# A change to a kernel

A Trainium2 kernel in raw Bass. Each change is traced through the code before it is run; then its result is given, and at the end why.

## The inputs

From the reference program:

~~~python
D_MODEL = 1024
BATCH = 1
SEQ = 512
DEPTH = 1
GRID_W = 64
CTX_LEN = 256
N_BRANCH = 3
BRANCH_WIDTH = D_MODEL // 2
POOL_WINDOWS = (2, 4, 8, 16)
POOL_GROUPS = len(POOL_WINDOWS)
POOL_GROUP_DIM = BRANCH_WIDTH // POOL_GROUPS
DIFF_HEAD_DIM = 64
DIFF_HEADS = BRANCH_WIDTH // (2 * DIFF_HEAD_DIM)
DIFF_V_DIM = 2 * DIFF_HEAD_DIM
DIFF_QK_WIDTH = DIFF_HEADS * 2 * DIFF_HEAD_DIM
DIFF_V_WIDTH = DIFF_HEADS * DIFF_V_DIM
ROPE_AXIS_FREQS = DIFF_HEAD_DIM // 4
ROPE_THETA = 10000.0
Q_BLOCK = 128
RWKV_HEAD = 64
RWKV_HEADS = BRANCH_WIDTH // RWKV_HEAD
RWKV_WIDTH = RWKV_HEADS * RWKV_HEAD
DECAY_LORA = 64
AAA_LORA = 64
GATE_LORA = 128
RWKV_SPLITS = (RWKV_WIDTH, RWKV_WIDTH, RWKV_WIDTH, 2 * DECAY_LORA, 2 * AAA_LORA, GATE_LORA)
RWKV_IN = 3 * RWKV_WIDTH + 2 * DECAY_LORA + 2 * AAA_LORA + GATE_LORA
IN_SPLITS = (BRANCH_WIDTH, DIFF_QK_WIDTH, DIFF_QK_WIDTH, DIFF_V_WIDTH, RWKV_IN, N_BRANCH * D_MODEL)
N_GROUPS = 4
EXPERTS_PER_GROUP = 8
TOP_K = 2
N_MOD = 6
def setup_inputs(seed=0):
    out = dict(first_inputs(seed))
    for name, value in second_inputs(seed + 1).items():
        if name != "x":
            out[name + "_2"] = value
    return out
def setup_inputs(seed=0):
    import zlib
    import numpy as np
    out = dict(_drawn_inputs(seed))
    spreads = {}
    factors = {'norm1_g': 3.363,
     'pool_scale': 2.903,
     'q_norm_g': 8.0,
     'k_norm_g': 8.0,
     'lambda_qk': 8.0,
     'subln_g': 5.804,
     'decay_w2': 5.369,
     'aaa_a2': 3.552,
     'k_k': 3.682,
     'k_a': 2.785,
     'gn_w': 8.0,
     'gn_b': 29.579,
     'ctx_2': 2.973,
     'ada_b_0_2': 2.799,
     'norm_mix_0_2': 8.0,
     'norm_ffn_0_2': 31.531,
     'hy_conv_b_2': 8.0,
     'hy_fb1_2': 8.0,
     'hy_fb2_2': 8.0,
     'hy_freq_2': 8.0,
     'ml_norm_g_2': 64.0,
     'ffn_conv_b_0_2': 47.89,
     'ada_b_1_2': 3.174,
     'norm_mix_1_2': 37.092,
     'norm_ffn_1_2': 47.493,
     'mla_q_norm_2': 48.463,
     'mla_kv_norm_2': 57.984,
     'ffn_conv_b_1_2': 64.0,
     'final_norm_2': 8.656,
     'norm2_g': 3.602,
     'ml_conv_w_2': 8.0,
     'ml_gate_b_2': 3.18}
    for name, (base, spread) in spreads.items():
        noise = np.random.default_rng([zlib.crc32(name.encode()), seed]).standard_normal(out[name].shape)
        drawn = base * np.exp(spread * noise) if base else spread * noise
        out[name] = jnp.asarray(drawn.astype(out[name].dtype))
    for name, factor in factors.items():
        out[name] = (out[name] * factor).astype(out[name].dtype)
    return out
~~~

## The kernel

This version passes the check below. Parts that the changes do not touch are left out, as marked.

~~~python
from contextlib import ExitStack, contextmanager
import numpy as np
import concourse.bass as bass
from concourse import mybir
ALU = mybir.AluOpType
ACT = mybir.ActivationFunctionType
F32 = mybir.dt.float32
AX = mybir.AxisListType.X
P = 128
D = 1024
KD = D // P
CTX = 256
LAT = 512
TOK = CTX + LAT
NT = TOK // P
NTC = CTX // P
# ... lines 17 to 22 left out
HD = 64
RH = 8
CH = 64
# ... lines 26 to 38 left out
def stage(nc, pool_queue=False, **names):
    sems = []
    handles = []
    for key, n in names.items():
        made = [nc.alloc_semaphore(f"{key}_{nc.next_id()}") for _ in range(n)]
# ... lines 44 to 109 left out
    at = 0
# ... lines 111 to 116 left out
def products(nc, m, jobs, xT, evac, evac_on, banks=4, kt=KD, wslots=WSLOTS, beside=None, width=512, split=False, k_chunks=1, side=(), pooled=None, whole=None, by_tile=None, early=None, late=None, own=None, filler=None, visited=None, trailing=None, kept=None):
# ... lines 118 to 397 left out
    rows = [row for row, of in enumerate(GATE_ROWS) if of[0] == i]
# ... lines 399 to 413 left out
def normed(nc, m, tiles, hT, affine, loads=None, sums=None):
# ... lines 415 to 419 left out
    with ExitStack() as ctx:
# ... lines 421 to 430 left out
        def bank(u):
# ... lines 432 to 567 left out
class HeadParts:
# ... lines 569 to 580 left out
    def made(self, h, step):
# ... lines 582 to 597 left out
def attention(nc, m, items, maps, scale, other_weight, heads=None):
# ... lines 599 to 736 left out
def load(nc, pairs):
    with stage(nc, landed=1) as (block, landed_sem):
        @block.sync
        def _(sp):
            for dst, src in pairs:
                sp.dma_start(dst[:], src).then_inc(landed_sem, 16)
            sp.wait_ge(landed_sem, 16 * len(pairs))
def opening(nc, m, a):
    first = [(m.cols, a["cols"]), (m.ident, a["ident"]), (m.lam_rows, a["rows"][:, 2 * HD:6 * HD].to_broadcast([P, 4 * HD]))]
    rows = [(x[:, t, :], a[name][t * P:(t + 1) * P, :]) for x, name, n in ((m.xc, "ctx", NTC), (m.x, "x", NTL)) for t in range(n)]
# ... lines 747 to 751 left out
    with ExitStack() as ctx:
        b = Memory()
        b.w, b.rows, b.junk = buffers(nc, ctx, w=[blocks, KD, 512], rows=[2, 512], junk=[2, D])
        with stage(nc, first=1, landed=len(rows), squared=1, w_landed=blocks, cond=1, cleared=1, made=1, copied=1, turned=1, lam=1, chain=1) as (
                block, first_sem, landed_sem, squared_sem, w_landed_sem, cond_sem, cleared_sem, made_sem, copied_sem, turned_sem, lam_sem, chain_sem):
            @block.sync
            def _(sp):
                for dst, src in first:
                    sp.dma_start(dst[:], src).then_inc(first_sem, 16)
                for f in range(blocks):
                    sp.dma_start(b.w[:, f, :, :], a["w_ada"][:, f * 512:(f + 1) * 512].rearrange("(k p) n -> p k n", p=P)).then_inc(w_landed_sem[f], 16)
                for q, (dst, src) in enumerate(rows):
                    sp.dma_start(dst, src).then_inc(landed_sem[q], 16)
                sp.wait_ge(landed_sem[len(rows) - 2], 16)
                bring_ahead(m, sp)
                for dst, src in later:
                    sp.dma_start(dst[:], src).then_inc(m.tables_sem, 16)
# ... lines 769 to 831 left out
def block_one(nc, m, a):
    with ExitStack() as outer:
# ... lines 834 to 843 left out
        rows = outer.enter_context(ExitStack())
# ... lines 845 to 857 left out
        with ExitStack() as mix:
# ... lines 859 to 863 left out
            def next_rows(sp):
                row = GATE_ROWS.index((0, 5, 0))
                for h in range(2):
                    sp.dma_start(expert_gate[64 * h:64 * (h + 1), :], m.gate_dram[row:row + 1, 512 * h:512 * (h + 1)].to_broadcast([64, 512])).then_inc(m.rows_sem, 16)
# ... lines 868 to 877 left out
class RowNorms:
    def __init__(self, nc, m):
        self.nc, self.m = nc, m
        self.squared_sem, self.summed_sem, self.rooted_sem, self.turned_sem = [
            nc.alloc_semaphore(name) for name in ("rows_squared", "rows_summed", "rows_rooted", "rows_turned")]
        heads = lambda x, t: x[:, t, :].rearrange("p (n e) -> p n e", e=HD)
        query, key = m.qk_gain[:, 0:HD], m.qk_gain[:, HD:2 * HD]
        self.rows = [(heads(m.q, t), query, t) for t in range(NTL)] + [(heads(m.k, t), key, t - NTC if t >= NTC else None) for t in range(NT)]
# ... lines 886 to 959 left out
def pool_branch(nc, m, a):
    with ExitStack() as ctx:
# ... lines 962 to 972 left out
        with stage(nc, diffed=1, copied=1, mapped=1, read=1) as (block, diffed_sem, copied_sem, mapped_sem, read_sem):
# ... lines 974 to 1005 left out
MASKS = ("below16", "rest_below", "above16", "rest_above", "above_eq", "below_eq", "above", "below")
# ... lines 1007 to 1023 left out
def rwkv_branch(nc, m, a, normed_inputs):
    m.hT_dram = nc.dram_tensor("normed_parts", [2, P, KD, TOK], F32R).ap()
    m.kept, m.back = nc.alloc_semaphore("normed_kept"), nc.alloc_semaphore("normed_back")
    with ExitStack() as ctx:
# ... lines 1028 to 1032 left out
        with ExitStack() as run:
            m.filled = nc.alloc_semaphore("rows_filled")
            m.y_dram = nc.dram_tensor("expert_rows", [TAB * SLOTS, D], F32).ap()
            m.w2, m.a2, m.kkn, m.S, m.cmask, m.cident, m.zeros = buffers(
                nc, run, w2=[512], a2=[512], kkn=[4, TOK], S=[4, 4, CH], cmask=[len(MASKS), CH], cident=[CH], zeros=[512])
            rwkv_start(nc, m, a)
            b = Memory()
            tile, flat, heads = [4, P], [512], [8, CH]
            b.sg, b.aa, b.cs, b.km, b.e_up, b.e_dn, b.e_pr, b.cf, b.at, b.bt, b.kt, b.wc = buffers(
                nc, run, sg=tile, aa=tile, cs=tile, km=tile, e_up=tile, e_dn=tile, e_pr=tile, cf=tile, at=tile, bt=tile, kt=tile, wc=[3, 4, 2])
            b.D, b.DT, b.NT, b.AKT, b.D2, b.D2T, b.D4, b.D4T, b.D8, b.TT = buffers(
                nc, run, D=heads, DT=heads, NT=heads, AKT=heads, D2=heads, D2T=heads, D4=heads, D4T=heads, D8=heads, TT=heads)
# ... lines 1045 to 1114 left out
RW_TILES = 2 * NT
RW_FIRST_LAT = 2 * NTC
def rwkv_start(nc, m, a):
    with stage(nc, landed=1, cleared=1, spread=1, chain=1) as (block, landed_sem, cleared_sem, spread_sem, chain_sem):
# ... lines 1119 to 1129 left out
        def _(dve):
# ... lines 1131 to 1133 left out
            nc.vector.tensor_tensor(m.cmask[:, :, :], m.masks[:, :, 0:CH], m.masks[:, :, CH:P], ALU.add).then_inc(cleared_sem, 1)
            nc.vector.tensor_tensor(m.cident[:, :], m.ident[:, 0:CH], m.ident[:, CH:P], ALU.add).then_inc(cleared_sem, 1)
            chain(nc.vector.tensor_tensor(m.kkn[:, :, :], m.rw[:, 4:8, :], bc(cols(m, "k_k").unsqueeze(2), TOK), ALU.mult))
# ... lines 1137 to 1140 left out
def rwkv_scan(nc, m, b):
    lat = lambda j: j >= RW_FIRST_LAT
    nth = lambda j: j - RW_FIRST_LAT + 1
    halves_of = [(p, hh, 2 * p + hh) for p in range(4) for hh in range(2)]
    C = lambda c: slice(CH * c, CH * (c + 1))
    H = lambda hh: slice(HD * hh, HD * (hh + 1))
    E = lambda g: slice(CH * g, CH * (g + 1))
    order_of = lambda j: (0, 1) if j % 2 == 0 else (1, 0)
    heads = lambda x: x.rearrange("q (g e) -> q g e", e=CH)
    by_half = lambda x: x.rearrange("q (p h) e -> q h p e", h=2)
    def span(j):
        t0 = rwkv_order(j)[1] * P
# ... lines 1153 to 1165 stand in the diff
            else:
                eng.wait_ge(y_added_sem, nth(j) - 4)
        def coef_free(eng, j):
            if nth(j) <= 4:
                eng.wait_ge(coef_copied_sem, nth(j))
            else:
                eng.wait_ge(coef_added_sem, nth(j) - 4)
        @block.sync
        def _(sp):
            view = m.y_dram.rearrange("(p f) (h n) -> p (f h) n", p=P, n=512)
            n = TAB * SLOTS // P // FILLS * (D // 512)
            for f in range(FILLS):
                sp.dma_start(view[:, f * n:(f + 1) * n, :], m.zeros[:, :].unsqueeze(1).to_broadcast([P, n, 512])).then_inc(m.filled, 16)
            sp.wait_ge(m.filled, 16 * FILLS)
        @block.tensor
        def _(pe):
            def product(bank, lhsT, rhs):
# ... lines 1183 to 1188 stand in the diff
                if j >= 1:
                    pe.wait_ge(d_new_sem, 3 * j)
                    pe.wait_ge(akt_new_sem, j)
                if j >= 1 and lat(j - 1):
                    pe.wait_ge(rb_new_sem, 2 * nth(j - 1) - 1)
                for w, x, bank in ((m.w2, 12, 6), (m.a2, 13, 7)):
                    for p in range(4):
                        mm = nc.tensor.matmul(m.ps[:, bank, p * P:(p + 1) * P], w[H(d), p * P:(p + 1) * P], m.rw[H(d), x, span(j)], start=True, stop=True)
                mm.then_inc(gates_made_sem, 1)
            def kind(lhs, rhs, at):
                for p in range(4):
                    for c in range(2):
                        for hh in range(2):
                            mm = nc.tensor.matmul(m.ps[C(c), 6 + hh, at * 256 + p * CH:at * 256 + (p + 1) * CH], lhs[H(hh), p, C(c)], rhs[H(hh), p, C(c)], start=True, stop=True)
                return mm
            def k12(j):
                pe.wait_ge(rows_new_sem, 3 * (j + 1))
# ... lines 1206 to 1211 left out
            def k34(j):
                pe.wait_ge(d_new_sem, 3 * (j + 1))
                last = kind(b.kt, b.at, 0)
                if lat(j):
                    pe.wait_ge(rt_new_sem, nth(j))
                    last = kind(b.bt, b.rt[j % 2], 1)
                last.then_inc(k34_made_sem, 1)
            def k5(j):
                pe.wait_ge(akt_new_sem, j + 1)
                pe.wait_ge(rb_new_sem, 2 * nth(j) - 1)
                pe.wait_ge(gated_sem, 8 * min(j + 2, RW_TILES))
                kind(b.kt, b.rt[j % 2], 0).then_inc(k5_made_sem, 1)
            def turn(x, bank):
                for p in range(4):
                    mm = nc.tensor.transpose(m.ps[:, bank, p * P:(p + 1) * P], x[:, p, :], m.ident)
                mm.then_inc(turned_sem, 1)
            def rows_turn(j):
                if lat(j):
                    pe.wait_ge(rb_new_sem, 2 * nth(j))
                else:
                    pe.wait_ge(akt_new_sem, j + 1)
# ... lines 1233 to 1235 left out
            def rest_turn(j):
                t = rwkv_order(j)[1]
                pe.wait_ge(rows_copied_sem, 3 * j + 1)
                turn(b.kt, 6)
                pe.wait_ge(akt_new_sem, j + 1)
                pe.wait_ge(rows_copied_sem, 3 * j + 2)
                for p, hh, g in halves_of:
                    for c in range(2):
# ... lines 1244 to 1250 stand in the diff
                elif j >= 1:
                    pe.wait_ge(gt_new_sem, j)
                for g in range(8):
                    for c in range(2):
                        mm = nc.tensor.matmul(m.ps[C(c), 3 + g // 4, (g % 4) * P:(g % 4 + 1) * P], b.TT[C(c), g, :], b.ZA[C(c), g, :], start=True, stop=True)
                    if g % 4 == 3:
                        mm.then_inc(ua_made_sem, 1)
            def gq(j, phase):
# ... lines 1259 to 1262 left out
                for p, hh, g in halves_of:
                    c = phase
                    mm = nc.tensor.matmul(m.ps[H(hh), 3, c * 256 + p * CH:c * 256 + (p + 1) * CH], b.UA[C(c), g, CH:P], b.bt_rows[j % 2][C(c), E(g)], start=True, stop=True)
                    if lat(j):
                        c = 1 - phase
                        mm = nc.tensor.matmul(m.ps[H(hh), 4, c * 256 + p * CH:c * 256 + (p + 1) * CH], b.UA[C(c), g, CH:P], b.RBT[j % 2][C(c), g, :], start=True, stop=True)
                mm.then_inc(gq_made_sem if phase else gq_begun_sem, 1)
            def carry_rows(j, i):
# ... lines 1271 to 1273 left out
                if 2 * j + i:
                    pe.wait_ge(s_new_sem, 2 * j + i)
                for p, hh, g in halves_of:
                    nc.tensor.matmul(m.ps[H(hh), 5, p * CH:(p + 1) * CH], b.kt_rows[j % 2][C(c), E(g)], m.v_rows[C(c), t, E(g)], start=(p == 0), stop=False)
# ... lines 1278 to 1280 left out
            def carry_state(j, i):
                d, c = j % 2, order_of(j)[i]
                pe.wait_ge(gt_new_sem, j + 1)
                pe.wait_ge(carried_sem, 2 * j + i + 1)
                for p, hh, g in halves_of:
                    mm = nc.tensor.matmul(m.ps[H(hh), 5, p * CH:(p + 1) * CH], b.GT[H(hh), c, p, :], m.S[H(hh), 2 * d + i, p, :], start=False, stop=(p == 3))
                mm.then_inc(s_made_sem, 1)
            def y_inner(j):
                t = rwkv_order(j)[1]
                pe.wait_ge(gt_new_sem, j + 1)
                pe.wait_ge(qt_new_sem, nth(j))
                pe.wait_ge(rb_new_sem, 2 * nth(j))
                for p, hh, g in halves_of:
                    for c in range(2):
                        nc.tensor.matmul(m.ps[C(c), 3 + hh, p * CH:(p + 1) * CH], b.RKT[j % 2][C(c), g, :], m.v_rows[C(c), t, E(g)], start=(p == 0), stop=False)
                for p, hh, g in halves_of:
                    for c in range(2):
                        mm = nc.tensor.matmul(m.ps[C(c), 3 + hh, p * CH:(p + 1) * CH], b.RBT[j % 2][C(c), g, :], b.UA[C(c), g, 0:CH], start=False, stop=False)
                mm.then_inc(y_begun_sem, 1)
            def y_state(j, i):
# ... lines 1301 to 1303 left out
                for p, hh, g in halves_of:
                    mm = nc.tensor.matmul(m.ps[C(c), 3 + hh, p * CH:(p + 1) * CH], b.QT[H(hh), c, p, :], m.S[H(hh), 2 * d + i, p, :], start=False, stop=(p == 3))
                if i:
                    mm.then_inc(y_made_sem, 1)
            def coef(j):
                pe.wait_ge(bonus_sem, 2 * nth(j))
                for p in range(4):
                    mm = nc.tensor.matmul(m.ps[0:RH, 2, 0:P], m.headsum[:, p, :], b.cf[:, p, :], start=(p == 0), stop=(p == 3))
                mm.then_inc(coef_made_sem, 1)
# ... lines 1313 to 1371 stand in the diff
                        coef(j + 1)
                if last:
                    if lat(j - 1):
# ... lines 1375 to 1382 stand in the diff
                    carry_state(j - 1, 1)
# ... lines 1384 to 1400 stand in the diff
                if j >= 1:
                    act.wait_ge(rows_new_sem, 3 * j)
                for name, dst, bank in (("w0", b.sg, 6), ("a0", b.aa, 7)):
                    for p in range(4):
                        nc.scalar.activation(dst[:, p, :], m.ps[:, bank, p * P:(p + 1) * P], ACT.Sigmoid, bias=cols(m, name)[:, 4 * d + p:4 * d + p + 1]).then_inc(gated_sem, 1)
            def exps(j):
                act.wait_ge(run_sem, j + 1)
                if j >= 1:
                    act.wait_ge(rows_new_sem, 3 * j)
                    act.wait_ge(wc_new_sem, j)
                    if lat(j - 1):
                        act.wait_ge(rt_new_sem, nth(j - 1))
                nc.scalar.activation(b.e_up[:, :, :], b.cs[:, :, :], ACT.Exp, scale=DECAY_C).then_inc(exps_made_sem, 1)
                act.wait_ge(pre_sem, j + 1)
                nc.scalar.activation(b.e_pr[:, :, :], b.sg[:, :, :], ACT.Exp, scale=-DECAY_C).then_inc(exps_made_sem, 1)
                nc.scalar.activation(b.e_dn[:, :, :], b.cs[:, :, :], ACT.Exp, scale=-DECAY_C).then_inc(exps_made_sem, 1)
            gates(0)
            for j in range(-1, RW_TILES + 1):
                now, last, new = 0 <= j < RW_TILES, j >= 1, j + 1 < RW_TILES
                if now:
                    copy_result(j, 1, b.D2, 0)
                    copy_result(j, 2, b.D2T, 1)
                if last:
                    for q in range(2):
                        act.wait_ge(ua_made_sem, 2 * (j - 1) + q + 1)
                        nc.scalar.copy(b.UA[:, 4 * q:4 * q + 4, :].rearrange("q g e -> q (g e)"), m.ps[:, 3 + q, :]).then_inc(ua_copied_sem, 1)
                if now:
                    act.wait_ge(turned_sem, 3 * j + 1)
                    nc.scalar.copy(b.ZA[:, :, CH:P], heads(m.ps[:, 6, :])).then_inc(rows_copied_sem, 1)
# ... lines 1430 to 1437 stand in the diff
                if now:
                    act.wait_ge(turned_sem, 3 * j + 3)
# ... lines 1440 to 1450 stand in the diff
                    nc.scalar.copy(m.coef[0:RH, t * P - CTX:t * P - CTX + P], m.ps[0:RH, 2, 0:P]).then_inc(coef_copied_sem, 1)
                if j + 2 < RW_TILES:
                    gates(j + 2)
                if last and lat(j - 1) and nth(j - 1) <= 4:
                    t = rwkv_order(j - 1)[1]
                    act.wait_ge(y_made_sem, nth(j - 1))
# ... lines 1457 to 1469 stand in the diff
            col = lambda name: bc(cols(m, name)[:, 0:4].unsqueeze(2), P)
            cmask = lambda name: m.cmask[:, MASKS.index(name), :].unsqueeze(1).unsqueeze(1).to_broadcast([P, 2, 4, CH])
            cident = lambda n: m.cident[:, :].unsqueeze(1).to_broadcast([P, n, CH])
            def decays(j):
                d, t = rwkv_order(j)
                dve.wait_ge(gated_sem, 8 * (j + 1))
                flat = lambda x: x[:, :, :].rearrange("p n e -> p (n e)")
# ... lines 1477 to 1479 left out
                nc.vector.tensor_tensor_scan(cs, restart, sg, 0.0, ALU.mult, ALU.add).then_inc(run_sem, 1)
                dve.wait_ge(run_sem, j + 1)
                nc.vector.tensor_tensor(b.sg[:, :, :], b.cs[:, :, :], b.sg[:, :, :], ALU.subtract).then_inc(pre_sem, 1)
            def keys(j):
                k = m.rw[:, 4:8, span(j)]
                if j > RW_FIRST_LAT:
# ... lines 1486 to 1489 left out
            def scaled(j):
                d, t = rwkv_order(j)
                end = 0 if d else CH - 1
# ... lines 1493 to 1495 left out
                nc.vector.scalar_tensor_tensor(b.at[:, :, :], m.kkn[:, :, span(j)], -1.0, b.e_pr[:, :, :], ALU.mult, ALU.mult).then_inc(rows_new_sem, 1)
                nc.vector.tensor_tensor(b.bt[:, :, :], b.aa[:, :, :], b.e_up[:, :, :], ALU.mult).then_inc(rows_new_sem, 1)
                nc.vector.tensor_tensor(b.kt[:, :, :], b.km[:, :, :], b.e_up[:, :, :], ALU.mult).then_inc(rows_new_sem, 1)
                nc.vector.tensor_copy(b.wc[:, j % 3, :, :], b.e_dn[:, :, :].rearrange("p n (c e) -> p n c e", e=CH)[:, :, :, end]).then_inc(wc_new_sem, 1)
            def scaled_r(j):
                if nth(j) > 2:
                    dve.wait_ge(qt_new_sem, nth(j - 2))
                nc.vector.tensor_tensor(b.rt[j % 2][:, :, :], m.rw[:, 0:4, span(j)], b.e_dn[:, :, :], ALU.mult).then_inc(rt_new_sem, 1)
            def masked(dst, at, name):
                src = m.ps[:, 6:8, at * 256:(at + 1) * 256].rearrange("q h (p e) -> q h p e", e=CH)
                return nc.vector.tensor_tensor(by_half(dst[:, :, :]), src, cmask(name), ALU.mult)
            def masks_d(j):
                lo, up = ("below", "above") if j % 2 == 0 else ("above", "below")
                dve.wait_ge(k12_made_sem, j + 1)
                masked(b.D, 0, lo + "16").then_inc(d_new_sem, 1)
                masked(b.DT, 1, up + "16").then_inc(d_new_sem, 1)
                if j:
                    dve.wait_ge(inv_made_sem, 14 * (j - 1) + 11)
                masked(b.NT, 1, "rest_" + up).then_inc(d_new_sem, 1)
                dve.wait_ge(d_new_sem, 3 * j + 2)
                nc.vector.tensor_tensor(b.ET[j % 2][:, :, :], b.DT[:, :, :], cident(8), ALU.add).then_inc(et_new_sem, 1)
            def masks_k(j):
                up = "above" if j % 2 == 0 else "below"
                dve.wait_ge(k34_made_sem, j + 1)
                masked(b.AKT, 0, up).then_inc(akt_new_sem, 1)
                if lat(j):
                    masked(b.RBT[j % 2], 1, up + "_eq").then_inc(rb_new_sem, 1)
            def masks_r(j):
# ... lines 1524 to 1532 stand in the diff
                dve.wait_ge(wc_new_sem, j + 1)
# ... lines 1534 to 1557 stand in the diff
                    if lat(j - 1):
# ... lines 1559 to 1575 stand in the diff
                    t = rwkv_order(j + 1)[1]
                    c = m.coef[0:RH, t * P - CTX:t * P - CTX + P]
                    dve.wait_ge(coef_made_sem, nth(j + 1))
# ... lines 1579 to 1586 stand in the diff
                    dve.wait_ge(y_made_sem, nth(j - 1))
                    dve.wait_ge(y_copied_sem, 4)
                    nc.vector.tensor_tensor(y, y, m.ps[:, 3:5, 0:256].rearrange("q h (p e) -> q h p e", e=HD), ALU.add).then_inc(y_added_sem, 1)
def rwkv_result(nc, m, a):
    with ExitStack() as ctx:
        b = Memory()
        b.mean, b.ss, b.root, b.rstd, b.sq, b.g2, b.t = buffers(
            nc, ctx, mean=[NTL * RH, 1], ss=[NTL * RH], root=[NTL * RH], rstd=[NTL * RH, 1], sq=[NTL * RH, HD], g2=[512], t=[KB, LAT])
# ... lines 1595 to 1623 left out
        with stage(nc, made=1, chain=1) as (block, made_sem, chain_sem):
# ... lines 1625 to 1713 left out
def route(nc, m, a, e):
    T = NTL
    with ExitStack() as ctx:
# ... lines 1717 to 1721 left out
        with stage(nc, logits=1, expd=1, masked=1, ranked=1, bent=1, rows_turned=1, rows_led=1, rows_read=1, chain=1) as (
# ... lines 1723 to 1752 left out
            def _(act):
                def lead(t):
                    act.wait_ge(rows_turned_sem, t + 1)
                    nc.scalar.copy(e.rows[0][:, t, :, :], turned(t)).then_inc(rows_led_sem, 1)
# ... lines 1757 to 1764 left out
            def _(dve):
# ... lines 1766 to 1782 left out
                v.tensor_tensor(b.e4[:, :, :], b.lg[:, :, :], bc(b.top[:, :].unsqueeze(2), N_GRP), ALU.subtract).then_inc(bent_sem, 1)
# ... lines 1784 to 1825 left out
def experts(nc, m, a, e):
    with ExitStack() as ctx:
# ... lines 1828 to 1833 left out
        with stage(nc, spreading=1, spread=1, turned=1, x_copied=1, g_made=1, u_made=1, silu=1, h_new=1, h_turned=1,
# ... lines 1835 to 1856 left out
            def _(pe):
# ... lines 1858 to 1869 left out
                with pe.Fori(0, pairs(pe)) as it:
                    pe.wait_ge(x_copied_sem, it + 1)
                    for u in range(2):
                        i = 2 * it + u
                        S = slice(SLOTS * u, SLOTS * (u + 1))
                        for w, bank, landed, made in ((wg, 2, g_in_sem, g_made_sem), (wu, 3, u_in_sem, u_made_sem)):
# ... lines 1876 to 1880 left out
                            mm.then_inc(made, 1)
# ... lines 1882 to 1901 left out
            def _(act):
                act.sem_inc(stored_sem[0], 32)
                act.sem_inc(stored_sem[1], 32)
                def copy_x(i):
                    act.wait_ge(turned_sem, i + 1)
                    act.wait_ge(u_made_sem, 2 * i + 2)
                    nc.scalar.copy(b.xT[:, :, :].rearrange("p k e -> p (k e)"), m.ps[:, 0:2, :].rearrange("p a b -> p (a b)")).then_inc(x_copied_sem, 1)
                copy_x(0)
                n = pairs(act)
                with act.Fori(0, n) as it:
                    for u in range(2):
# ... lines 1913 to 1916 left out
                        nc.scalar.copy(b.hT[:, :, :].rearrange("p k e -> p (k e)"), m.ps[:, 4, half(u)]).then_inc(h_copied_sem, 1)
# ... lines 1918 to 1926 left out
            def _(dve):
                ids = e.place_id[:, :].unsqueeze(1).to_broadcast([P, NTL, P])
                def spread_pair(pair):
                    for j, dst in enumerate((b.first, b.second)):
                        nc.vector.tensor_tensor(dst[:, :, :], ids, bc(e.place[:, j, :].unsqueeze(2), P), ALU.is_equal).then_inc(spreading_sem, 1)
# ... lines 1932 to 1950 left out
def combine(nc, m, e):
    with ExitStack() as ctx:
        b = Memory()
        b.r0, b.r1, b.junk = buffers(nc, ctx, r0=[NTL, D], r1=[NTL, D], junk=[2, 512])
        rows = (b.r0, b.r1)
        blocks = [(x[:, t, 512 * c:512 * (c + 1)], at + t, c) for x, at, n in ((m.xc, 0, NTC), (m.x, NTC, NTL)) for t in range(n) for c in range(2)]
        with stage(nc, pool_queue=True, landed=8, chain=1, added=1, squared=1) as (block, landed_sem, chain_sem, added_sem, squared_sem):
# ... lines 1958 to 2014 left out
QSCALE = float(P) ** -0.5
# ... lines 2016 to 2021 left out
def second_block(nc, m, a):
    lat = [(t, m.x[:, t, :]) for t in range(NTL)]
# ... lines 2024 to 2064 left out
                        sp.dma_start(m.final_gain[:, :], a["rows"][:, 6 * HD:6 * HD + D].to_broadcast([P, D])).then_inc(m.rows_sem, 16)
# ... lines 2066 to 2102 left out
def tapped(nc, m, w, c0, tiles, cw, cb, ncw, dst, side=()):
# ... lines 2104 to 2128 left out
def hyena_convolution(nc, m, a):
# ... lines 2130 to 2135 left out
    with ExitStack() as ctx:
# ... lines 2137 to 2146 left out
        with ExitStack() as c1:
# ... lines 2148 to 2150 left out
            R = slice(0, HD)
            order = [g for seg in (1, 0) for table in range(2) for g in groups(seg, table)]
            early, late = order[0:2 * counts[1]], order[2 * counts[1]:]
            with stage(nc, landed=1, last_in=1, tables_in=4, decays=2, gated=1, turned=1, taken=1, made=1, reduced=1, sined=1, read=1, dft_made=1, dft_read=1, chain=1) as (
# ... lines 2155 to 2231 left out
                def _(dve):
# ... lines 2233 to 2239 left out
                    for t in range(NT):
# ... lines 2241 to 2244 left out
                        last = nc.vector.tensor_tensor(b.Ks[:, t, :], m.ps[:, 3 + 2 * (t % 2), :], dec[:, 512:1024], ALU.mult)
# ... lines 2246 to 2310 left out
def mlstm(nc, m, a):
    with ExitStack() as ctx:
# ... lines 2313 to 2319 left out
        def evac(out, j, at, chain):
# ... lines 2321 to 2325 left out
            dst, bias = (m.gf, "gate_f") if at[0] else (m.gi, "gate_i")
# ... lines 2327 to 2330 left out
        with ExitStack() as c1:
            b = Memory()
            b.e, b.one, b.F, b.r, b.mu = buffers(nc, c1, e=[TOK], one=[TOK], F=[2, TOK], r=[2, TOK], mu=[2, TOK])
            R = slice(0, 8)
            with stage(nc, expd=1, bent=1, rows=1, turned=1, chain=1) as (block, expd_sem, bent_sem, rows_sem, turned_sem, chain_sem):
# ... lines 2336 to 2346 left out
                def _(dve):
# ... lines 2348 to 2363 left out
                    for d in range(2):
                        last = v.tensor_tensor(b.r[R, d, :], m.gi[R, :], b.F[R, d, :], ALU.subtract)
# ... lines 2366 to 2389 left out
def mlstm_heads(nc, m, a):
# ... lines 2391 to 2399 left out
    with ExitStack() as ctx:
# ... lines 2401 to 2411 left out
        with stage(nc, landed=1, spread=1, copied=1, masked=1, scored=1, expd=1, weighed=1, valued=1, stored=1, chain=1) as (
# ... lines 2413 to 2419 left out
            def _(pe):
# ... lines 2421 to 2426 left out
                def scores(i):
# ... lines 2428 to 2430 left out
                    bank, first = score_at(i)
# ... lines 2432 to 2483 left out
            def _(dve):
# ... lines 2485 to 2499 left out
                for i, (h, k) in enumerate(units):
# ... lines 2501 to 2507 left out
                    bank, first = score_at(i)
                    score = m.ps[:, bank:bank + 2, :].rearrange("p a b -> p (a b)")
                    for d in range(2):
                        dve.wait_ge(expd_sem, 2 * i + d + 1)
                        for lo, hi in runs_of(d, k):
                            w = w_at(h, d, k, lo, hi).rearrange("p t e -> p (t e)")
                            last = v.scalar_tensor_tensor(w, score[:, (lo - first) * P:(hi - first) * P], QSCALE, w, ALU.mult, ALU.mult)
# ... lines 2515 to 2519 left out
def latent_attention(nc, m, a):
    with ExitStack() as ctx:
        m.v, m.knT, m.krT, m.qnT = buffers(nc, ctx, v=[NT, D], knT=[8, TOK], krT=[1, TOK], qnT=[8, LAT])
        with ExitStack() as c1:
# ... lines 2524 to 2543 left out
            with stage(nc, summed=1, rooted=1, chain=1) as (block, summed_sem, rooted_sem, chain_sem):
# ... lines 2545 to 2550 left out
                def _(dve):
# ... lines 2552 to 2560 left out
                    for c in range(2):
                        C = slice(c * HD, (c + 1) * HD)
# ... lines 2563 to 2605 left out
        with ExitStack() as split:
            heads = HeadParts(nc, m, split)
# ... lines 2608 to 2666 left out
        m.ps = ctx.enter_context(nc.psum_tensor("banks", [P, 8, 512], F32))
# ... lines 2668 to 2687 left out
def tables():
# ... lines 2689 to 2707 left out
    made = {"below16": below & block, "rest_below": below & ~block, "above16": above & block, "rest_above": above & ~block,
# ... lines 2709 to 2760 left out
    parts, where, at = [], {}, 0
# ... lines 2762 to 2797 left out
~~~

## The check

Each version is built for the chip and then run in the instruction-level simulator with its race detector on. The run must end, and the outputs must be finite and agree with the reference within bounds. A version can fail by a data race, a semaphore race, a deadlock, NaN or inf, wrong values, a read of memory that it has not written, or a refusal by the build. The simulator fills memory that was never written with NaN and refuses most reads of bytes that still belong to an earlier tile.

## Change 1, to the kernel above

~~~diff
--- before.py
+++ after.py
@@ -1153,13 +1153,18 @@
         return slice(t0, t0 + P)
     with stage(nc, gates_made=1, k12_made=1, k34_made=1, k5_made=1, turned=1, z_made=1, inv_made=1, ua_made=1, gq_made=1, s_made=1, y_made=1, coef_made=1, gq_begun=1, carried=1, y_begun=1,
                gated=1, exps_made=1, rows_copied=1, z_copied=1, inv_copied=1, ua_copied=1, y_copied=1, coef_copied=1,
-               run=1, pre=1, rows_new=1, wc_new=1, rt_new=1, d_new=1, akt_new=1, rb_new=1, et_new=1, inv_added=1, gt_new=1, qt_new=1, s_new=1, y_added=1, coef_added=1,
+               eyed=1, run=1, pre=1, rows_new=1, wc_new=1, rt_new=1, d_new=1, akt_new=1, rb_new=1, et_new=1, inv_added=1, gt_new=1, qt_new=1, s_new=1, y_added=1, coef_added=1,
                bonus=1, chain=1) as (
             block, gates_made_sem, k12_made_sem, k34_made_sem, k5_made_sem, turned_sem, z_made_sem, inv_made_sem, ua_made_sem, gq_made_sem, s_made_sem, y_made_sem, coef_made_sem, gq_begun_sem, carried_sem, y_begun_sem,
             gated_sem, exps_made_sem, rows_copied_sem, z_copied_sem, inv_copied_sem, ua_copied_sem, y_copied_sem, coef_copied_sem,
-            run_sem, pre_sem, rows_new_sem, wc_new_sem, rt_new_sem, d_new_sem, akt_new_sem, rb_new_sem, et_new_sem, inv_added_sem, gt_new_sem, qt_new_sem, s_new_sem, y_added_sem, coef_added_sem,
+            eyed_sem, run_sem, pre_sem, rows_new_sem, wc_new_sem, rt_new_sem, d_new_sem, akt_new_sem, rb_new_sem, et_new_sem, inv_added_sem, gt_new_sem, qt_new_sem, s_new_sem, y_added_sem, coef_added_sem,
             bonus_sem, chain_sem):
-        E_, M_, MT_, M2_, Y_ = b.D8, b.D2, b.D2T, b.D4, b.D4T
+        low_and_fourth, high_and_second = b.D, b.DT
+        T16, M_, MT_, TT16, M2_eye = b.D2, b.D2T, b.D4T, b.D4, b.D2
+        D4_eye, D8_eye, M_eye = b.AKT, b.D8, b.D8
+        COPIES, ADDS, EYES = 10, 4, 3
+        def by_rows(at):
+            return m.ps[:, 0:2, 256 * at:256 * (at + 1)].rearrange("q a (p e) -> q a p e", e=CH)
         def y_free(eng, j):
             if nth(j) <= 4:
                 eng.wait_ge(y_copied_sem, nth(j))
@@ -1183,6 +1188,12 @@
                 for p, hh, g in halves_of:
                     for c in range(2):
                         mm = nc.tensor.matmul(m.ps[C(c), bank, E(g)], lhsT[C(c), g, :], rhs[C(c), g, :], start=True, stop=True)
+                mm.then_inc(inv_made_sem, 1)
+            def turned_product(at, lhsT, rhs):
+                for p in range(4):
+                    for rows, out in ((0, 0), (1, 1), (0, 1), (1, 0)):
+                        mm = nc.tensor.matmul(m.ps[C(out), rows, 256 * at + p * CH:256 * at + (p + 1) * CH], lhsT[C(rows), 2 * p + out, :], rhs[C(rows), 2 * p + out, :],
+                                              start=True, stop=True)
                 mm.then_inc(inv_made_sem, 1)
             def gates(j):
                 d, t = rwkv_order(j)
@@ -1244,7 +1255,7 @@
                         mm = nc.tensor.matmul(m.ps[C(c), 7, E(g)], b.AKT[C(c), g, :], m.v_rows[C(c), t, E(g)], start=True, stop=True)
                 mm.then_inc(z_made_sem, 1)
             def ua(j):
-                pe.wait_ge(inv_added_sem, 5 * (j + 1))
+                pe.wait_ge(inv_added_sem, ADDS * (j + 1))
                 pe.wait_ge(z_copied_sem, j + 1)
                 if j >= 1 and lat(j - 1):
                     y_free(pe, j - 1)
@@ -1313,59 +1324,56 @@
             gates(0)
             for j in range(-1, RW_TILES + 1):
                 now, last, new = 0 <= j < RW_TILES, j >= 1, j + 1 < RW_TILES
-                et = b.ET[j % 2]
+                et, second_eye, Y_ = b.ET[j % 2], b.ET[(j + 1) % 2], b.ET[j % 2]
+                copied, added, eyed = COPIES * j, ADDS * j, EYES * j
                 if now:
                     pe.wait_ge(d_new_sem, 3 * j + 2)
+                    turned_product(0, b.DT, b.D)
                     if j:
-                        pe.wait_ge(inv_added_sem, 5 * j - 1)
-                    product(0, b.DT, b.D)
-                    product(1, b.D, b.DT)
+                        pe.wait_ge(inv_added_sem, added)
+                    turned_product(1, b.D, b.DT)
                 if last:
                     ua(j - 1)
                 if now:
                     rows_turn(j)
-                    pe.wait_ge(inv_copied_sem, 9 * j + 2)
-                    pe.wait_ge(et_new_sem, j + 1)
-                    product(0, b.D2T, b.D2)
-                    product(1, b.D2, b.D2T)
-                    if j:
-                        pe.wait_ge(inv_added_sem, 5 * j)
-                    product(2, b.D2, et)
+                    pe.wait_ge(inv_copied_sem, copied + 2)
+                    turned_product(0, b.D2T, b.D2)
+                    turned_product(1, b.D2, b.D2T)
                     rest_turn(j)
-                if now:
-                    pe.wait_ge(inv_copied_sem, 9 * j + 4)
-                    product(0, b.D4T, b.D4)
-                    pe.wait_ge(inv_added_sem, 5 * j + 1)
-                    product(2, b.D4, et)
+                    pe.wait_ge(inv_copied_sem, copied + 4)
+                    turned_product(0, b.D4T, b.D4)
                 if last:
                     gq(j - 1, 0)
                     carry_rows(j - 1, 0)
                 if now:
-                    pe.wait_ge(inv_copied_sem, 9 * j + 5)
-                    pe.wait_ge(inv_added_sem, 5 * j + 2)
-                    product(1, b.D8, et)
+                    pe.wait_ge(et_new_sem, j + 1)
+                    pe.wait_ge(eyed_sem, eyed + 2)
+                    turned_product(1, et, D4_eye)
                 if last:
                     gq(j - 1, 1)
                 if now:
-                    pe.wait_ge(inv_added_sem, 5 * j + 3)
-                    for p, hh, g in halves_of:
-                        for c in range(2):
-                            mm = nc.tensor.matmul(m.ps[C(c), 0, E(g)], et[C(c), g, :], m.cident[C(c), :], start=True, stop=True)
-                    mm.then_inc(inv_made_sem, 1)
+                    pe.wait_ge(inv_added_sem, added + 1)
+                    if lat(j):
+                        coef_free(pe, j)
+                    product(2, D8_eye, second_eye)
+                    pe.wait_ge(inv_copied_sem, copied + 6)
+                    turned_product(0, high_and_second, low_and_fourth)
+                    turned_product(1, low_and_fourth, high_and_second)
                 if new:
                     k12(j + 1)
                 if last:
                     carry_state(j - 1, 0)
                 if now:
-                    pe.wait_ge(inv_copied_sem, 9 * j + 6)
+                    pe.wait_ge(inv_copied_sem, copied + 7)
                     pe.wait_ge(d_new_sem, 3 * (j + 1))
-                    product(0, b.NT, E_)
-                    product(1, E_, b.NT)
+                    turned_product(0, b.NT, T16)
+                    pe.wait_ge(inv_added_sem, added + 2)
+                    turned_product(1, T16, b.NT)
                 if last and lat(j - 1):
                     y_inner(j - 1)
                 if now:
-                    pe.wait_ge(inv_copied_sem, 9 * j + 8)
-                    product(0, MT_, M_)
+                    pe.wait_ge(inv_copied_sem, copied + 9)
+                    turned_product(1, MT_, M_)
                 if new:
                     k34(j + 1)
                     if lat(j + 1):
@@ -1375,8 +1383,8 @@
                         y_state(j - 1, 0)
                     carry_rows(j - 1, 1)
                 if now:
-                    pe.wait_ge(inv_copied_sem, 9 * j + 9)
-                    product(1, M2_, et)
+                    pe.wait_ge(inv_added_sem, added + 3)
+                    turned_product(0, M2_eye, TT16)
                 if j + 2 < RW_TILES:
                     gates(j + 2)
                 if last:
@@ -1384,17 +1392,16 @@
                     if lat(j - 1):
                         y_state(j - 1, 1)
                 if now:
-                    pe.wait_ge(inv_added_sem, 5 * j + 4)
-                    if new and lat(j + 1):
-                        coef_free(pe, j + 1)
-                    product(2, M_, Y_)
+                    pe.wait_ge(inv_copied_sem, copied + 10)
+                    pe.wait_ge(eyed_sem, eyed + 3)
+                    turned_product(1, M_eye, Y_)
                 if new and lat(j + 1):
                     k5(j + 1)
         @block.scalar
         def _(act):
-            def copy_result(j, made, dst, bank):
+            def copy_result(j, made, dst, at):
                 act.wait_ge(inv_made_sem, 14 * j + made)
-                nc.scalar.copy(dst[:, :, :], heads(m.ps[:, bank, :])).then_inc(inv_copied_sem, 1)
+                nc.scalar.copy(by_half(dst[:, :, :]), by_rows(at)).then_inc(inv_copied_sem, 1)
             def gates(j):
                 d, t = rwkv_order(j)
                 act.wait_ge(gates_made_sem, j + 1)
@@ -1430,8 +1437,6 @@
                     act.wait_ge(turned_sem, 3 * j + 2)
                     nc.scalar.copy(b.bt_rows[j % 2][:, :], m.ps[:, 7, :]).then_inc(rows_copied_sem, 1)
                     copy_result(j, 3, b.D4, 0)
-                    if j:
-                        act.wait_ge(inv_added_sem, 5 * j)
                     copy_result(j, 4, b.D4T, 1)
                 if new:
                     exps(j + 1)
@@ -1440,11 +1445,13 @@
                     nc.scalar.copy(b.kt_rows[j % 2][:, :], m.ps[:, 6, :]).then_inc(rows_copied_sem, 1)
                     act.wait_ge(z_made_sem, j + 1)
                     nc.scalar.copy(b.ZA[:, :, 0:CH], heads(m.ps[:, 7, :])).then_inc(z_copied_sem, 1)
-                    copy_result(j, 6, b.D8, 0)
-                    copy_result(j, 9, E_, 0)
+                    copy_result(j, 6, low_and_fourth, 1)
+                    act.wait_ge(inv_made_sem, 14 * j + 7)
+                    nc.scalar.copy(high_and_second[:, :, :], heads(m.ps[:, 2, :])).then_inc(inv_copied_sem, 1)
+                    copy_result(j, 8, T16, 0)
                     copy_result(j, 10, M_, 0)
                     copy_result(j, 11, MT_, 1)
-                    copy_result(j, 12, M2_, 0)
+                    copy_result(j, 13, b.ET[j % 2], 0)
                 if new and lat(j + 1) and nth(j + 1) <= 4:
                     act.wait_ge(coef_made_sem, nth(j + 1))
                     t = rwkv_order(j + 1)[1]
@@ -1457,13 +1464,26 @@
                     nc.scalar.copy(m.y[:, t - NTC, :].rearrange("q (p h e) -> q h p e", h=2, e=HD), m.ps[:, 3:5, 0:256].rearrange("q h (p e) -> q h p e", e=HD)).then_inc(y_copied_sem, 1)
         @block.gpsimd
         def _(pool):
-            for j in range(RW_FIRST_LAT, RW_TILES):
+            eye = m.cident[:, :].unsqueeze(1).to_broadcast([P, 8, CH])
+            def with_eye(dst, x):
+                nc.gpsimd.tensor_tensor(dst[:, :, :], x[:, :, :], eye, ALU.add).then_inc(eyed_sem, 1)
+            def bonus(j):
                 pool.wait_ge(rows_new_sem, 3 * (j + 1))
                 if nth(j) > 1:
                     pool.wait_ge(coef_made_sem, nth(j) - 1)
                 nc.gpsimd.tensor_tensor(b.cf[:, :, :], b.km[:, :, :], m.rw[:, 0:4, span(j)], ALU.mult).then_inc(bonus_sem, 1)
                 pool.wait_ge(bonus_sem, 2 * nth(j) - 1)
                 nc.gpsimd.tensor_tensor(b.cf[:, :, :], b.cf[:, :, :], bc(cols(m, "r_k")[:, 0:4].unsqueeze(2), P), ALU.mult).then_inc(bonus_sem, 1)
+            for j in range(RW_TILES):
+                pool.wait_ge(inv_copied_sem, COPIES * j + 2)
+                with_eye(b.ET[(j + 1) % 2], b.D2T)
+                pool.wait_ge(inv_copied_sem, COPIES * j + 3)
+                pool.wait_ge(z_made_sem, j + 1)
+                with_eye(D4_eye, b.D4)
+                if j + 1 < RW_TILES and lat(j + 1):
+                    bonus(j + 1)
+                pool.wait_ge(inv_copied_sem, COPIES * j + 8)
+                with_eye(M_eye, M_)
         @block.vector
         def _(dve):
             chain = Chain(dve, chain_sem)
@@ -1524,9 +1544,13 @@
                 up = "above" if j % 2 == 0 else "below"
                 dve.wait_ge(k5_made_sem, nth(j))
                 masked(b.RKT[j % 2], 0, up + "_eq").then_inc(rb_new_sem, 1)
-            def add_result(j, made, x, dst, bank):
+            def result_with_eye(j, made, dst, at):
                 dve.wait_ge(inv_made_sem, 14 * j + made)
-                nc.vector.tensor_tensor(dst[:, :, :], heads(m.ps[:, bank, :]), x[:, :, :], ALU.add).then_inc(inv_added_sem, 1)
+                eye = m.cident[:, :].unsqueeze(1).unsqueeze(1).to_broadcast([P, 2, 4, CH])
+                nc.vector.tensor_tensor(by_half(dst[:, :, :]), by_rows(at), eye, ALU.add).then_inc(inv_added_sem, 1)
+            def take_result(j, made, dst, at):
+                dve.wait_ge(inv_made_sem, 14 * j + made)
+                nc.vector.tensor_copy(by_half(dst[:, :, :]), by_rows(at)).then_inc(inv_added_sem, 1)
             def state(j, i):
                 d, c = j % 2, order_of(j)[i]
                 dve.wait_ge(s_made_sem, 2 * j + i + 1)
@@ -1534,24 +1558,15 @@
                 nc.vector.tensor_tensor(m.S[:, 2 * d + 1 - i, :, :], heads(m.ps[:, 5, 0:256]), bc(b.wc[:, j % 3, :, c:c + 1], CH), ALU.mult).then_inc(s_new_sem, 1)
             for j in range(-1, RW_TILES + 1):
                 now, last, new = 0 <= j < RW_TILES, j >= 1, j + 1 < RW_TILES
-                et = b.ET[j % 2]
                 if now and lat(j):
                     masks_r(j)
                 if new:
                     decays(j + 1)
-                if now:
-                    dve.wait_ge(et_new_sem, j + 1)
-                    add_result(j, 5, et, et, 2)
-                if new:
                     keys(j + 1)
                 if now:
-                    dve.wait_ge(inv_added_sem, 5 * j + 1)
-                    add_result(j, 7, et, et, 2)
+                    result_with_eye(j, 5, D8_eye, 0)
                 if new:
                     scaled(j + 1)
-                if now:
-                    dve.wait_ge(inv_added_sem, 5 * j + 2)
-                    add_result(j, 8, et, et, 1)
                 if last:
                     dve.wait_ge(gq_made_sem, j)
                     nc.vector.tensor_tensor(b.GT[:, :, :, :].rearrange("q c p e -> q (c p) e"), heads(m.ps[:, 3, :]), cident(8), ALU.add).then_inc(gt_new_sem, 1)
@@ -1559,17 +1574,18 @@
                         rt = b.rt[(j - 1) % 2][:, :, :].rearrange("q p (c e) -> q c p e", e=CH)
                         dve.wait_ge(rt_new_sem, nth(j - 1))
                         nc.vector.tensor_tensor(b.QT[:, :, :, :], m.ps[:, 4, :].rearrange("q (c p e) -> q c p e", c=2, e=CH), rt, ALU.add).then_inc(qt_new_sem, 1)
+                if now:
+                    take_result(j, 9, TT16, 1)
                 if new and lat(j + 1):
                     scaled_r(j + 1)
                 if new:
                     masks_d(j + 1)
                 if last:
                     state(j - 1, 0)
+                if now:
+                    result_with_eye(j, 12, M2_eye, 1)
                 if new:
                     masks_k(j + 1)
-                if now:
-                    dve.wait_ge(inv_added_sem, 5 * j + 3)
-                    add_result(j, 13, et, Y_, 1)
                 if last:
                     state(j - 1, 1)
                 if new and lat(j + 1) and nth(j + 1) > 4:
@@ -1579,8 +1595,7 @@
                     dve.wait_ge(coef_copied_sem, 4)
                     nc.vector.tensor_tensor(c, c, m.ps[0:RH, 2, 0:P], ALU.add).then_inc(coef_added_sem, 1)
                 if now:
-                    dve.wait_ge(inv_added_sem, 5 * j + 4)
-                    add_result(j, 14, Y_, b.TT, 2)
+                    take_result(j, 14, b.TT, 1)
                 if last and lat(j - 1) and nth(j - 1) > 4:
                     t = rwkv_order(j - 1)[1]
                     y = m.y[:, t - NTC, :].rearrange("q (p h e) -> q h p e", h=2, e=HD)
~~~

### Trace

1. Hunks in order.
- Stage: adds `eyed_sem`, new aliases, `COPIES, ADDS, EYES = 10, 4, 3`, and `by_rows(at)` = banks 0:2, columns 256·at onward.
- `turned_product`: writes `m.ps[C(out), rows, 256*at...]`, increments `inv_made_sem`.
- `ua`: waits `inv_added_sem >= 4(j+1)`.
- PE loop: the 14 products are rearranged; product 7 goes to bank 2; new waits on `eyed_sem`.
- `copy_result` reads `by_rows(at)`; one ACT wait is removed; copies are of products 1, 2, 3, 4, 6, 7, 8, 10, 11, 13.
- Pool: three `with_eye` adds per trip; `bonus(j+1)` moves into that loop.
- DVE: `result_with_eye` (5, 12), `take_result` (9, 14); the `add_result` calls and their waits go.

2. Counts. PE increments per trip: 1, 2; 3, 4; 5; 6; 7 (bank 2); 8, 9; 10, 11; 12; 13; 14. That is 14, matching `14 * j`. ACT copies number 10, DVE results 4, Pool adds 3. `NT = 6`, so `RW_TILES = 12` and `RW_FIRST_LAT = 4`. The constants agree.

3. Does `turned_product` keep row tiles in separate banks? The operands start at partition `C(rows)` and the bank index is `rows`. Rows 0 to 63 always write bank 0 and rows 64 to 127 always write bank 1. Each output is 64×64 and lies inside one bank. The row tiles stay apart.

4. Layout. The output `ps[C(out), rows, p*64..]` holds chunk `rows` of head `2p+out`. The reader pairs `by_half(dst)` "q h p e" with "q a p e", so `dst[C(out), 2p+rows]` receives it. Each turned product therefore swaps chunk and head parity.
- Products 1 and 2 are swapped, 3 and 4 normal, 5 swapped.
- Product 6 (`et`, `D4_eye`) takes two normal operands and gives a swapped result.
- Product 7 is a plain `product` of `D8_eye` and `second_eye`, both swapped, and stays swapped.
- Products 8 and 9 are normal, 10 and 11 swapped, 12 normal (`M2_eye`); `TT16` is normal.
- Product 13 is swapped, `M_eye` is swapped, and product 14 is normal, as `ua` needs.
The parity holds throughout.

5. PSUM sharing. Before the change each product filled a bank of its own. Now `at=0` and `at=1` both span banks 0 and 1 on all 128 partitions and differ only in columns. The Trainium skill, "PSUM — Partial Sum Buffer", states that two different engines on one bank × quadrant at once raise a collision even on disjoint columns, and that guarding goes by bank, not address. The question is whether a reader of one half can overlap a writer of the other half.

6. Trip j=0, first pair. PE waits `d_new_sem >= 2` and runs `turned_product(0, b.DT, b.D)`, so `inv_made` becomes 1. `if j:` is false, so `turned_product(1, b.D, b.DT)` follows with no wait and writes banks 0 and 1, columns 256 to 511. ACT runs `copy_result(0, 1, b.D2, 0)`: it waits only for `inv_made_sem >= 1` and then reads banks 0 and 1, columns 0 to 255, on all quadrants. No line orders that read against the 16 matmuls of product 2. In the old code the pair was `product(0, ...)`, `product(1, ...)` with the first copy reading bank 0 alone, so the banks differed. The new pair puts a ScalarE read and a TensorE write unordered on the same banks.

7. Later trips. At j=5 the wait between the two products is `inv_added_sem >= 20`, which is `take_result(4, 14, b.TT, 1)`. It frees the `at=1` columns but has no relation to ACT's copy of product 1. The same pattern repeats elsewhere:
- Products 3 and 4 against `copy_result(j, 3, b.D4, 0)`.
- Products 8 and 9 against `copy_result(j, 8, T16, 0)`.
- Product 6 waits `eyed + 2`, not `added + 1`, while DVE reads product 5 from `by_rows(0)`.
- ACT's copy of product 8 (`at=0`) and DVE's `take_result(j, 9, TT16, 1)` are two readers of the same banks with no wait between them.
- Product 1 of trip j+1 is issued before the wait on `added`, beside DVE's read of product 14.
At j=11 nothing differs. The missing order is present on every trip.

8. Same columns reused.
- Products 3 and 4 wait `copied + 2`, and product 5 waits `copied + 4`.
- Product 8 follows the wait `added + 1` and `copied + 6`, which also frees `at=1` for product 9.
- Product 10 waits `copied + 7`, product 11 `added + 2`, product 12 `copied + 9`.
- Product 13 (`at=0`) follows `copied + 9`; product 14 follows `added + 3`.
- Product 1 of the next trip follows `copied + 10`.
At byte level every reuse is closed, so the exposure of steps 6 and 7 is at bank level only.

9. SBUF aliases.
- `b.D` is overwritten by copy 5 after `inv_made >= 14j+6`. `masks_d(j)` writes `D` and reads `DT` for `ET`; PE waits `et_new_sem >= j+1` before product 6, which orders that read ahead of copy 6 into `b.DT`.
- `masks_d(j+1)` rewrites `D` and `DT` after `k12_made`. `k12(j+1)` follows products 8 and 9 on PE, and matmuls complete in program order.
- `masks_d(j+1)` writes `ET[(j+1)%2]`, which is `second_eye`, read by product 7 earlier still.
- Pool writes `ET[(j+1)%2]` after `copied + 2`, which follows product 14 of the previous trip.
- `D4_eye` in `b.AKT` waits `z_made_sem`; `masks_k(j+1)` rewrites it after `k34(j+1)`, later than product 6.
- `T16` overwrites `b.D2` after product 8. `M_` overwrites `b.D2T`, which Pool read in its first add, ordered through `eyed + 2`.
- `TT16` overwrites `b.D4`, read by Pool's second add, under the same wait.
- `M_eye` in `b.D8` waits `copied + 8`, after product 7. DVE rewrites `D8` after product 5 of the next trip.
Each alias has its closing wait, and each is written before its first read.

10. Bank 2. Product 7 waits `coef_free(pe, j)` for latent j; `coef(j)` ran in trip j−1 and its reader increments in that trip. `coef(j+1)` comes after the wait `copied + 6`, which is ACT's copy of bank 2. Both directions are ordered.

11. Cycles. `bonus(j+1)` waits `rows_new >= 3(j+2)` from `scaled(j+1)`, which DVE reaches after product 5. PE needs the bonus only at `coef(j+1)`. `rest_turn(j)` raises `z_made` before PE waits `eyed + 2`. The bodies of `keys` and `rows_turn` are partly left out. The printed lines form no cycle. Pool operands are all SBUF, which is legal.

12. Weighing. Counts, layout parity, aliases and same-column reuse close. What stays open is step 6: ACT reads banks 0 and 1 while PE writes the other columns of those banks with no semaphore between, first at j=0 and several times per trip after that. The lack of order holds on every schedule, and the check counts a PSUM bank conflict as a data race. The version would pass only if conflicts were tracked by bytes alone. The forecast is a data race, met at the first pair of turned products.

Verdict before the run: it fails with a data race (chance of passing: 22 in 100).

### Result

The version failed with a data race.

~~~text
PsumBankConflict: PSUM bank conflict (core 0): Activation READ(banks) and the earlier PE WRITE(banks) both use PSUM bank 0, partitions 0-31, and nothing orders them: the earlier instruction is PE instruction #825 and engine Activation is only synchronized with PE instructions through #816.
Prior Instruction I-1939 :  PE Matmult out=[dt.float32@banks_set+384:[[4096, 64], [1, 64]]] in=[dt.float32@DT_1770_set+256:[[512, 64], [1, 64]], dt.float32@D_1769_set+256:[[512, 64], [1, 64]]] start_tensor_calc=True stop_tensor_calc=True tile_size=(64, 64) tile_position=(0, 0) 
Current Instruction I-7868 : ACT TensorCopy wait:S[inv_made_1801]>=1 out=[dt.float32@D2_1773_set:[[512, 128], [64, 2], [128, 4], [1, 64]]] in=[dt.float32@banks_set:[[4096, 128], [512, 2], [1, 256]]]  update:S[inv_copied_1814]++1
~~~

## Trying a fix

Step 6 found this fault. PE's I-1939 writes `banks_set+384`, product 2's `at=1`, p=2; ACT's I-7868 waits only for `inv_made>=1` before reading both banks. PE #825 lies beyond #816. Step 7's places get the same cure: readers wait for the pair, writers for every earlier reader.

~~~diff
--- before.py
+++ after.py
@@ -1329,7 +1329,7 @@
                 if now:
                     pe.wait_ge(d_new_sem, 3 * j + 2)
-                    turned_product(0, b.DT, b.D)
                     if j:
                         pe.wait_ge(inv_added_sem, added)
+                    turned_product(0, b.DT, b.D)
                     turned_product(1, b.D, b.DT)
                 if last:
@@ -1349,9 +1349,9 @@
                     pe.wait_ge(et_new_sem, j + 1)
                     pe.wait_ge(eyed_sem, eyed + 2)
+                    pe.wait_ge(inv_added_sem, added + 1)
                     turned_product(1, et, D4_eye)
                 if last:
                     gq(j - 1, 1)
                 if now:
-                    pe.wait_ge(inv_added_sem, added + 1)
                     if lat(j):
                         coef_free(pe, j)
@@ -1367,6 +1367,6 @@
                     pe.wait_ge(inv_copied_sem, copied + 7)
                     pe.wait_ge(d_new_sem, 3 * (j + 1))
+                    pe.wait_ge(inv_added_sem, added + 2)
                     turned_product(0, b.NT, T16)
-                    pe.wait_ge(inv_added_sem, added + 2)
                     turned_product(1, T16, b.NT)
                 if last and lat(j - 1):
@@ -1426,5 +1426,5 @@
                 now, last, new = 0 <= j < RW_TILES, j >= 1, j + 1 < RW_TILES
                 if now:
-                    copy_result(j, 1, b.D2, 0)
+                    copy_result(j, 2, b.D2, 0)
                     copy_result(j, 2, b.D2T, 1)
                 if last:
@@ -1437,5 +1437,5 @@
                     act.wait_ge(turned_sem, 3 * j + 2)
                     nc.scalar.copy(b.bt_rows[j % 2][:, :], m.ps[:, 7, :]).then_inc(rows_copied_sem, 1)
-                    copy_result(j, 3, b.D4, 0)
+                    copy_result(j, 4, b.D4, 0)
                     copy_result(j, 4, b.D4T, 1)
                 if new:
@@ -1449,6 +1449,6 @@
                     act.wait_ge(inv_made_sem, 14 * j + 7)
                     nc.scalar.copy(high_and_second[:, :, :], heads(m.ps[:, 2, :])).then_inc(inv_copied_sem, 1)
-                    copy_result(j, 8, T16, 0)
-                    copy_result(j, 10, M_, 0)
+                    copy_result(j, 9, T16, 0)
+                    copy_result(j, 11, M_, 0)
                     copy_result(j, 11, MT_, 1)
                     copy_result(j, 13, b.ET[j % 2], 0)
@@ -1576,4 +1576,5 @@
                         nc.vector.tensor_tensor(b.QT[:, :, :, :], m.ps[:, 4, :].rearrange("q (c p e) -> q c p e", c=2, e=CH), rt, ALU.add).then_inc(qt_new_sem, 1)
                 if now:
+                    dve.wait_ge(inv_copied_sem, COPIES * j + 7)
                     take_result(j, 9, TT16, 1)
                 if new and lat(j + 1):
~~~

Copies 1, 3, 8 and 10 now follow both products of their pair. Products 1, 6 and 10 follow DVE's reads of 14, 5 and 9, and DVE's read of 9 follows ACT's copy of 8. All counts stay 14, 10, 4 and 3. The printed lines give the earlier waits no cycle; left-out waits in `keys` or `scaled`, or a fault hidden behind this one, remain the risk. Chance of passing: 83 in 100.

The patched version passed the check.

The pass confirms that ordering by bank clears the reported conflict and that no hidden one follows in the simulator; the patched version was not run on a chip. The patch cures the fault, and no hunk was tested alone. It gives up the overlap of copies 1, 3, 8 and 10 with the pair's second product, which is the overlap that the bank rule forbids. A wait of PE for `copied + 1` before product 2 would order the first pair the other way round and allow no overlap either; it was not run. The pair 10 and 11, absent from step 7, is mended too.

## Why change 1 failed

The rule comes from the Trainium skill, "PSUM — Partial Sum Buffer": two engines on one bank and quadrant at once collide even at different addresses. Before the change `product(0, ...)` and `product(1, ...)` filled separate banks, and the first copy read bank 0 alone. A chip is harmed too: an overlap raises `PSUM_COLLISION`, and colliding reads mostly return wrong data.

The trace in hindsight. Steps 5 and 6 decided it and hold: the bank rule, and the first copy against the second product at j=0. The result settles the doubt of step 12: the conflict is tracked by bank and partitions, not by bytes. The further pairs of step 7 were not reported, since the run ended at the first; the patched version orders each of them. Step 7 left out, among others, product 11 against the copy of product 10, product 10 against DVE's read of product 9, and ACT's copy of product 6 against DVE's read of product 5; these three are ordered as well. Its "At j=11 nothing differs" is too wide: the last item of its list does not arise there, since no product 1 follows trip 11. Step 11 rested partly on left-out bodies, and the patched version's run met no deadlock.

To carry over. When a change packs two matmul results into different columns of the same PSUM banks, check every ScalarE or VectorE access to one part against each TensorE write and each access by the other engine to the other part that could overlap it: each pair needs an order by semaphore, judged by bank and quadrant, not by column range.
